# A change to a kernel

A Trainium2 kernel in raw Bass. Each change is traced through the code before it is run; then its result is given, and at the end why.

## The inputs

From the reference program:

~~~python
D_MODEL = 1024
BATCH = 1
SEQ = 1024
DEPTH = 2
DEC_BATCH = 1
DEC_SEQ = 64
PAST_LEN = 512
CHUNK = 64
HEAD_DIM = 64
SB_WIDTH = D_MODEL // 2
SB_HEADS = SB_WIDTH // HEAD_DIM
SGU_WIDTH = D_MODEL // 2
SGU_GROUPS = 8
SGU_GROUP_DIM = SGU_WIDTH // SGU_GROUPS
SGU_CHUNK = 128
QBLK = 128
IN_WIDTH = 3 * SB_WIDTH + 2 * SGU_WIDTH
MIX_WIDTH = SB_WIDTH + SGU_WIDTH
SSM_GROUP = 16
SSM_GROUPS = D_MODEL // SSM_GROUP
SSM_STATE = 64
STEP_MIN = 1e-3
STEP_MAX = 1e-1
_FFN_RAW = (8 * D_MODEL + 2) // 3
FFN_HIDDEN = ((_FFN_RAW + 255) // 256) * 256
N_AB = (DEPTH + 1) // 2
N_SSM = DEPTH // 2
RMS_EPS = 1e-6
kernel_name = 'stream_sb_gmlp_s5_step'
~~~

The reference program's inputs, by name, type and shape:

~~~text
x_prompt: float32 [1, 1024, 1024]
x_sample: float32 [1, 64, 1024]
cache_sb_k: float32 [1, 1, 512, 8, 64]
cache_sb_v: float32 [1, 1, 512, 8, 64]
state_ssm_re: float32 [1, 1, 64, 64]
state_ssm_im: float32 [1, 1, 64, 64]
norm_mix: float32 [2, 1024]
norm_ffn: float32 [2, 1024]
norm_final: float32 [1024]
ab_w_in: float32 [1, 1024, 2560]
sgu_w: float32 [1, 8, 128, 128]
sgu_b: float32 [1, 8, 128]
ab_w_out: float32 [1, 1024, 1024]
ssm_lam_re: float32 [1, 64, 64]
ssm_lam_im: float32 [1, 64, 64]
ssm_log_step: float32 [1, 64]
ssm_b_re: float32 [1, 64, 64, 16]
ssm_b_im: float32 [1, 64, 64, 16]
ssm_c_re: float32 [1, 64, 16, 64]
ssm_c_im: float32 [1, 64, 16, 64]
ssm_d: float32 [1, 1024]
ssm_w_glu: float32 [1, 1024, 2048]
ffn_w_gate: float32 [2, 1024, 2816]
ffn_w_up: float32 [2, 1024, 2816]
ffn_w_down: float32 [2, 2816, 1024]
~~~

## The kernel

This version passes the check below. Parts that the changes do not touch are left out, as marked.

~~~python
from contextlib import ExitStack
import concourse.bass as bass
from concourse import mybir
from concourse.alu_op_type import AluOpType as ALU
F32 = mybir.dt.float32
F32R = mybir.dt.float32r
ACT = mybir.ActivationFunctionType
P = 128
D = 1024
KD = D // P
SEQ, DEC = 1024, 64
T = SEQ + DEC
TILES = [(i * P, min(P, T - i * P)) for i in range((T + P - 1) // P)]
CHUNKS = [(0, 384), (384, 384), (768, 320)]
NC = len(CHUNKS)
HD = 64
HEADS = 8
SB = HEADS * HD
PAST = 512
QT, KT, VT, UT, GT = 0, 4, 8, 12, 16
# ... lines 21 to 27 left out
NCH = T // L
CW = (L + 1) * 16
# ... lines 30 to 47 left out
def build(nc, A, O):
    with ExitStack() as ctx:
        sems = {}
        def sem(name):
            if name not in sems:
                sems[name] = ctx.enter_context(nc.semaphore(name))
            return sems[name]
# ... lines 55 to 57 left out
        def plan(off, *specs):
            got = []
            for name, shape, dt in specs:
                n = 4
                for s in shape[1:]:
                    n *= s
                assert off + n <= SIZE, (name, off + n)
                got.append(nc.alloc_sbuf_tensor_at(name, shape, dt, offset=base + off))
                off += n
            return got + [off]
        ident, ones, cols, off = plan(0, ("ident", [P, P], F32), ("ones", [P, P], F32), ("cols", [P, 64], F32))
        off_a = off
        abuf, fbuf, rms, off = plan(off, ("abuf", [P, 2, 384], F32), ("fbuf", [P, 2, 384], F32), ("rms", [P, 2, 384], F32))
        raw, off_w = plan(off, ("raw", [P, 2, D], F32))
        whi, wlo, off_h = plan(off_w, ("whi", [P, 6, D], F32R), ("wlo", [P, 6, D], F32R))
        hhi, hlo, off_x = plan(off_h, ("hhi", [P, KD * T], F32R), ("hlo", [P, KD * T], F32R))
        x, off_g = plan(off_x, ("x", [P, KD * T], F32))
        gh, gl, off_end = plan(off_g, ("gh", [P, 4 * T], F32R), ("gl", [P, 4 * T], F32R))
        xin, nrow, _ = plan(off_g, ("xin", [P, 2, D], F32), ("nrow", [P, P], F32))
        zst, _ = plan(off_g, ("zst", [P, 2, T], F32))
        tokkv, oa = plan(off_a, ("tokkv", [P, 2, 9, P], F32))
        assert oa <= off_a + 3 * 3072
        zt, tok, wsr, wsT, bT, ug, mg, tri0, _ = plan(
            off_x, ("zt", [P, 2, T], F32), ("tok", [P, 2, 9, P], F32), ("wsr", [P, 8, P], F32), ("wsT", [P, 8, P], F32),
            ("bT", [P, 4, P], F32), ("ug", [P, 2, T], F32), ("mg", [P, 2, 384], F32), ("tri0", [P, P], F32))
        KCOL = T + 64 + PAST
        kS, qS, kst, oa = plan(
            off_x, ("kS", [P, 4, KCOL], F32R),
            ("qS", [P, 4, 2, T], F32R),
            ("kst", [P, T + PAST], F32))
# ... lines 88 to 93 stand in the diff
        assert oa <= off_h
        splo, _ = plan(off_raw, ("splo", [P, 4, 2, 512], F32R))
        eb, bo, co_, pb, _ = plan(off_x, ("eb", [P, 3, 8, NCH], F32), ("bo", [P, 8, 2, P], F32), ("co", [P, 8, 2, CW], F32),
                                  ("pb", [P, 2, GP, L], F32))
        assert _ <= off_g
        ct, bb, pc, sc, ek, par, pp, off_t, = plan(
            off_g + 2 * T * 4, ("ct", [P, 2, GP, 16], F32), ("bb", [P, 2, GP, 16], F32), ("pc", [P, 2, GP, L + 1], F32),
            ("sc", [P, 20, GP], F32), ("ek", [P, 2, GP, 7], F32), ("par", [P, 5, GP], F32), ("pp", [P, 4, GP], F32))
        t1, t2, _ = plan(off_t, ("t1", [P, 8 * CW], F32), ("t2", [P, 8 * CW], F32))
        assert _ <= off_end
        lt, craw, lstep, _ = plan(off_t, ("lt", [P, 5, P], F32), ("craw", [P, 2, 8, 64], F32), ("lstep", [P, 2], F32))
# ... lines 105 to 107 left out
        br, bt, zb1, oa = plan(off_w, ("br", [P, 4, 2, P], F32), ("bt", [P, 4, 2, P], F32), ("zb1", [P, T], F32))
        assert oa <= off_w + 4 * D * 4
        tm, kt, p4, _ = plan(off_w + 6 * D * 4, ("tm", [P, 2, 8, P], F32), ("kt", [P, 8, P], F32), ("p4", [P, 4, GP], F32))
        u, ca, sh, oa = plan(off_h, ("u", [P, 2, 8, NCH], F32), ("ca", [P, 3, 4, 2, CW], F32), ("sh", [P, 2, 2, 4, NCH], F32))
        assert oa <= off_h + KD * T * 4
        yp, _ = plan(off_h + KD * T * 4, ("yp", [P, KD * T], F32))
        e3, xx, v1, v2, v3, w1, w2, yy, zb0, oa = plan(
# ... lines 115 to 117 left out
        assert oa <= off_g
        zb = [zb0, zb1]
        v1, v2, v3, w1, w2 = v1[:], v2[:], v3[:], w1[:], w2[:]
        hp, _ = plan(off_g, ("hp", [P, KD * T], F32))
        fin, fout, _ = plan(off_w - 2 * D * 4 - 3072, ("fin", [P, 4, GP], F32), ("fout", [P, 4, P], F32))
        sq, _ = plan(off_g, ("sq", [P, 6, 384], F32))
        ssum, _ = plan(off_end, ("ssum", [P, NC, 384], F32))
        yf, _ = plan(off_h, ("yf", [P, KD * T], F32))
        yo, _ = plan(off_g, ("yo", [P, 2, D], F32))
        ps = ctx.enter_context(nc.psum_tensor("ps", [P, 8, 512], F32))
        zT = nc.dram_tensor("zT", [IN_TILES * P, T], F32).ap()
        kcT = nc.dram_tensor("kcT", [SB, PAST], F32).ap()
# ... lines 130 to 140 left out
        dneg = rms[:, 1, 0:P]
# ... lines 142 to 154 left out
        def load_slab(sp, t, src, i=None, b=0):
# ... lines 156 to 161 left out
        def slab_hi(act, t, left=None, count=0, i=None, b=0, per=0):
# ... lines 163 to 165 left out
            act.activation(whi[:, slot(t), :], raw[:, t % 2, :], ACT.Copy).then_inc(sem("w_hi"), 1)
        def slab_lo(pool, t, i=None, b=0):
            pool.wait_ge(sem("w_hi"), step(t + 1, i, b))
            pool.tensor_tensor(wlo[:, slot(t), :], raw[:, t % 2, :], whi[:, slot(t), :].bitcast(F32),
                               ALU.subtract).then_inc(sem("w_lo"), 1)
# ... lines 171 to 175 left out
        def eight(pe, out, s, c, ready=None):
            s0, n = CHUNKS[c]
            for k in range(KD):
                if ready:
                    ready(c, k)
                o = k * T + s0
                mm = three(pe, out[:, 0:n], s, k * P, hhi[:, o:o + n], hlo[:, o:o + n], k == 0, k == KD - 1)
            return mm
        def acc(v):
            return ps[:, 4 + v % 4, :]
        def pe_single(pe, t, i=None, b=0, ready=None):
            pe.wait_ge(sem("w_lo"), step(t + 1, i, b))
            for c in range(NC):
                v = NC * t + c
                if v >= 4:
                    pe.wait_ge(sem("acc_used"), step(v - 3, i, NC * b))
                eight(pe, acc(v), slot(t), c, ready).then_inc(sem("acc_ready"), 1)
        def pe_pair(pe, t, v0, i=None, b=0, per=0, ready=None):
            pe.wait_ge(sem("w_lo"), step(t + 2, i, b))
            for c in range(NC):
# ... lines 196 to 198 left out
                if ready:
                    s0, n = CHUNKS[c]
                    for k in range(KD):
                        ready(c, k)
                        o = k * T + s0
# ... lines 204 to 239 left out
        def add_square(pool, k, c, f):
# ... lines 241 to 247 left out
            pool.tensor_tensor(ssum[:, c, 0:n], ssum[:, c, 0:n], sqbuf(k, a)[:, 0:n], ALU.add).then_inc(sem("n_add"), 1)
# ... lines 249 to 261 left out
        def x_in(eng, c):
            last = (3, 6, 9)[c]
            eng.wait_ge(sem("xt_a"), last)
            eng.wait_ge(sem("xt_v"), last)
        def norm_act(act, k, split):
# ... lines 267 to 276 left out
            def his(c, tiles=range(KD)):
                s, n = CHUNKS[c]
                for f in tiles:
                    e = c * KD + f
                    act.wait_ge(sem("n_f"), n_units(k, e + 1))
                    act.activation(hhi[:, f * T + s:f * T + s + n], fbuf[:, e % 2, 0:n], ACT.Copy).then_inc(sem("n_hi"), 1)
# ... lines 283 to 317 left out
        def norm_pool(pool, k):
            for c, (s, n) in enumerate(CHUNKS):
                for f in range(KD):
# ... lines 321 to 323 left out
                    pool.tensor_tensor(hlo[:, o:o + n], fbuf[:, e % 2, 0:n], hhi[:, o:o + n].bitcast(F32),
                                       ALU.subtract).then_inc(sem("n_lo"), 1)
        def h_ready(k):
            return lambda eng: (lambda c, f: eng.wait_ge(sem("n_lo"), n_split(k, KD * c + f + 1)))
# ... lines 328 to 336 left out
        def ffn_sp(sp, f, skip=0):
# ... lines 338 to 354 left out
        def ffn_act(act, f, start_sem, start_count):
# ... lines 356 to 379 left out
            for c in range(NC):
                for m in range(KD):
                    act.wait_ge(sem("acc_used"), f.acc + (PARTS - 1) * KD * NC + c * KD + m + 1)
                    square(act, f.norm + 1, c, m)
                    if f.l == 1:
                        o, n = m * T + CHUNKS[c][0], CHUNKS[c][1]
                        act.activation(yf[:, o:o + n], x[:, o:o + n], ACT.Identity, scale=cols[:, 32 + m:33 + m]).then_inc(sem("yg"), 1)
        def ffn_pool(pool, f):
            def lo(v0, half, i=None):
                for c, (s, n) in enumerate(CHUNKS):
# ... lines 390 to 392 left out
                    pool.tensor_tensor(gl[:, bass.ds(o, n)], fbuf[:, v % 2, 0:n], gh[:, bass.ds(o, n)].bitcast(F32),
                                       ALU.subtract).then_inc(sem("hid_lo"), 1)
# ... lines 395 to 412 left out
        def ffn_pe(pe, f):
            def down(t, v0, h0, i=None, buf=None):
                buf = (i % 2) * (2 * T) if buf is None else buf
                pe.wait_ge(sem("w_lo"), step(t + 2, i, 6))
                for c, (s, n) in enumerate(CHUNKS):
                    pe.wait_ge(sem("hid_lo"), step(h0 + c + 1, i, 6))
                    for m in range(KD):
                        v = v0 + c * KD + m
                        pe.wait_ge(sem("acc_used"), step(v - 3, i, KD * NC))
# ... lines 422 to 437 left out
        def ffn_dve(dve, f):
# ... lines 439 to 449 left out
            def residual(v0, i=None):
                for c, (s, n) in enumerate(CHUNKS):
                    for m in range(KD):
# ... lines 453 to 455 left out
                        dve.tensor_tensor(xo, acc(v)[:, 0:n], xo, ALU.add).then_inc(sem("acc_used"), 1)
# ... lines 457 to 469 left out
        def tp_taken(eng, u):
            if u < TP_V:
                eng.wait_ge(sem("tp_used_v"), u + 1)
            else:
                eng.wait_ge(sem("tp_used_a"), u + 1 - TP_V)
        def kv_pe(pe, m, i=None, t=0):
            pe.wait_ge(sem("acc_used"), step(NC * (KT + m + 1), i, NC * 4))
# ... lines 477 to 481 left out
        def kv_act(act, m):
# ... lines 483 to 488 left out
            act.activation(tokkv[0:DEC, m % 2, 8, :], ps[0:DEC, 2, 256:384], ACT.Copy).then_inc(sem("kv_used"), 1)
# ... lines 490 to 495 left out
        def tr_sp(sp):
# ... lines 497 to 499 left out
            for j in range(4):
                for a in range(2):
                    sp.dma_start(bT[64 * a:64 * a + 64, j, :], A["sgu_b"][0, 2 * j + a:2 * j + a + 1, :].to_broadcast([64, P])
                                 ).then_inc(sem("bT_loaded"), 16)
            for n in range(8, 17):
# ... lines 505 to 520 left out
                if n >= 9:
                    m = n - 1
                    tp_taken(sp, tp_no[(m, 0 if 8 <= m < 12 else 2)])
                    cs = slice((m % 4) * P, (m % 4 + 1) * P)
# ... lines 525 to 533 left out
        def tok_free(eng, n):
            if n >= 10:
                eng.wait_ge(sem(f"tok_out{n % 2}"), 16 * ((n - 8) // 2))
            if n >= 14:
                eng.wait_ge(sem("mix_mm"), NC * (n - 13))
        def tr_pe(pe):
            pe.wait_ge(sem("ws_loaded"), 16)
            pe.wait_ge(sem("acc_used"), NC * IN_TILES)
            for g in range(8):
                mm = pe.transpose(ps[:, 6 + g // 4, (g % 4) * P:(g % 4 + 1) * P], wsr[:, g, :], ident[:])
            mm.then_inc(sem("ws_mm"), 1)
            for u, (n, b) in enumerate(tp_units):
# ... lines 546 to 549 left out
                for r in range(4 if 8 <= n < 12 else 3):
                    if 8 <= n < 12:
                        mm = pe.transpose(ps[:, u % 6, r * P:(r + 1) * P], zt[:, n % 2, r * P:(r + 1) * P], ident[:])
                    else:
                        s, w = TILES[3 * b + r]
                        mm = pe.transpose(ps[0:w, u % 6, r * P:(r + 1) * P], zt[:, n % 2, s:s + w], ident[:])
# ... lines 556 to 558 left out
        def gate_pe(pe, j):
            tp_taken(pe, tp_no[(12 + j, 2)])
            pe.wait_ge(sem("ws_t"), 8)
            for c in range(NC):
# ... lines 563 to 565 left out
                for r in range(3):
                    w = TILES[3 * c + r][1]
                    for a in range(2):
                        mm = pe.matmul(ps[64 * a:64 * a + 64, 6 + s % 2, r * P:r * P + w],
                                       tok[0:w, (12 + j) % 2, 3 * c + r, 64 * a:64 * a + 64], wsT[0:w, 2 * j + a, 0:w],
                                       start=True, stop=True, skip_group_check=True)
                mm.then_inc(sem("mix_mm"), 1)
        def tr_dve(dve):
            for u, (n, b) in enumerate(tp_units[:TP_V]):
# ... lines 575 to 582 left out
                else:
                    dve.tensor_copy(tok[0:DEC, n % 2, 8, :], ps[0:DEC, u % 6, 256:384]).then_inc(sem("tp_part"), 1)
                    dve.wait_ge(sem("tp_part"), sum(1 for m, bb in tp_units[:u + 1] if bb == 2))
# ... lines 586 to 591 left out
            for s in range(4 * NC):
                j, c = divmod(s, NC)
                s0, n = CHUNKS[c]
# ... lines 595 to 597 left out
                for r in range(3):
                    w = TILES[3 * c + r][1]
                    ins = dve.tensor_tensor(mg[:, s % 2, r * P:r * P + w], ps[:, 6 + s % 2, r * P:r * P + w], bT[:, j, 0:w], ALU.add)
# ... lines 601 to 604 left out
                dve.tensor_tensor(mg[:, s % 2, 0:n], mg[:, s % 2, 0:n], ug[:, j % 2, s0:s0 + n], ALU.mult).then_inc(sem("mix_f"), 1)
        def tr_act(act):
            for j in range(4):
# ... lines 608 to 622 left out
                for c in range(NC):
                    s = NC * j + c
                    s0, w = CHUNKS[c]
                    act.wait_ge(sem("mix_f"), 2 * s + 2)
                    o = (4 + j) * T + s0
                    act.activation(hhi[:, o:o + w], mg[:, s % 2, 0:w], ACT.Copy).then_inc(sem("mix_hi"), 1)
        def tr_pool(pool):
# ... lines 630 to 638 left out
            for s in range(4 * NC):
                j, c = divmod(s, NC)
                s0, w = CHUNKS[c]
                o = (4 + j) * T + s0
                pool.wait_ge(sem("mix_hi"), s + 1)
                pool.tensor_tensor(hlo[:, o:o + w], mg[:, s % 2, 0:w], hhi[:, o:o + w].bitcast(F32), ALU.subtract).then_inc(sem("mix_lo"), 1)
        units = []
        for pr in range(HEADS // 2):
            for q0, w, blocks in ((0, 512, range(3, -1, -1)), (512, 512, range(7, -1, -1)), (SEQ, DEC, range(4, -1, -1))):
                blocks = list(blocks)
                for b in blocks:
                    if q0 < SEQ:
                        off = max(0, b * P - q0)
                        units.append(dict(pr=pr, q0=q0, off=off, w=w - off, kc=b * P, vb=b, diag=b * P >= q0))
                    else:
                        units.append(dict(pr=pr, q0=q0, off=0, w=w, kc=SEQ if b == 4 else T + 64 + b * P,
                                          vb=8 if b == 4 else 9 + b, diag=b == 4))
                    units[-1].update(first=b == blocks[0], last=b == blocks[-1], total=w)
        NU = len(units)
        PAIR_U = NU // (HEADS // 2)
# ... lines 659 to 668 stand in the diff
            else:
                eng.wait_ge(sem("u_rest"), i + 1 - group_no[i])
        def k_load(sp, g):
            kr = slice((KT * P + g * HD), (KT * P + g * HD + HD))
            for a in range(2):
                sp.dma_start(kst[64 * a:64 * a + 64, 0:T], zT[kr, :]).then_inc(sem("k_loaded"), 16)
                sp.dma_start(kst[64 * a:64 * a + 64, T:T + PAST], kcT[g * HD:g * HD + HD, :]).then_inc(sem("k_loaded"), 16)
        def q_load(sp, g):
            for a in range(2):
                sp.dma_start(qst[64 * a:64 * a + 64, :], zT[g * HD:g * HD + HD, :]).then_inc(sem("q_loaded"), 16)
        def at_sp(sp):
            sp.wait_ge(sem("mix_lo"), 4 * NC)
            sp.wait_ge(sem("tok_out0"), 16 * 4)
# ... lines 682 to 688 stand in the diff
                    k_load(sp, g)
                    sp.wait_ge(sem("q_lo"), 2 * g)
                    q_load(sp, g)
                if g % 2 == 0:
                    pr = g // 2
                    if pr >= 2:
                        sp.wait_ge(sem("u_pv"), PAIR_U * (pr - 1))
                    cs = slice(pr * P, pr * P + P)
# ... lines 697 to 699 left out
            sp.wait_ge(sem("u_z"), NU)
            sp.dma_start(x[:], xs).then_inc(sem("x_back"), 16)
            sp.wait_ge(sem("u_pv"), NU)
        def at_pool_make(pool):
# ... lines 704 to 709 left out
            pool.memset(kS[:, :, T:T + 64].bitcast(F32), 0.0).then_inc(sem("pool"), 1)
            pool.memset(dneg, 0.0).then_inc(sem("pool"), 1)
# ... lines 712 to 714 left out
            pool.affine_select(out=dneg, in_=dneg, compare_op=ALU.is_gt, fill=NEG, base=0, pattern=[[1, P]],
                               channel_multiplier=-1).then_inc(sem("pool"), 1)
            pool.affine_select(out=esp[:, 0, 0, 0:P], in_=esp[:, 0, 0, 0:P], compare_op=ALU.is_ge, fill=0.0, base=0,
                               pattern=[[-1, P]], channel_multiplier=1).then_inc(sem("pool"), 1)
            pool.affine_select(out=esp[:, 0, 1, 0:P], in_=esp[:, 0, 1, 0:P], compare_op=ALU.is_gt, fill=0.0, base=0,
                               pattern=[[1, P]], channel_multiplier=-1).then_inc(sem("pool"), 1)
# ... lines 721 to 730 stand in the diff
                    act.wait_ge(sem("k_loaded"), 64 * (g + 1))
                    act.activation(kS[:, g % 4, 0:T], kst[:, 0:T], ACT.Copy).then_inc(sem("k_hi"), 1)
                    act.activation(kS[:, g % 4, T + 64:KCOL], kst[:, T:T + PAST], ACT.Copy).then_inc(sem("k_hi"), 1)
                else:
                    act.wait_ge(sem("q_loaded"), 32 * (g + 1))
                    for v in range(2):
                        act.activation(qS[:, g % 4, v, :], qst[:], ACT.Copy).then_inc(sem("q_hi"), 1)
            for g in range(2):
                for s in range(2):
                    prepare(g, s)
            for i in range(-LEAD, NU + 2):
                if 0 <= i < NU:
                    act.wait_ge(sem("u_t"), i + 1)
                    tb = tz[:, i % 4, :, 0:units[i]["w"]]
                    act.activation(tb, tb, ACT.Exp).then_inc(sem("u_w"), 1)
                if i >= 2 and units[i - 2]["last"]:
                    u, g = units[i - 2], group_no[i - 2]
                    act.wait_ge(sem("u_pv"), i - 1)
                    o = u["pr"] * T + u["q0"]
                    act.activation(hhi[:, o:o + u["total"]], ps[:, 6 + g % 2, 0:u["total"]], ACT.Copy).then_inc(sem("o_hi"), 1)
                n = i + LEAD
# ... lines 752 to 783 stand in the diff
                    tb = tz[:, i % 4, :, 0:w]
                    dve.wait_ge(sem("u_tri"), i + 1)
                    dve.tensor_tensor(tb, tb, ps[:, 4:6, u["off"]:u["off"] + w], ALU.subtract).then_inc(sem("u_t"), 1)
                c = i + LEAD
                if c < NU:
                    u, w = units[c], units[c]["w"]
                    tb = tz[:, c % 4, :, 0:w]
                    dve.wait_ge(sem("u_z"), c + 1)
# ... lines 792 to 808 stand in the diff
                    if n >= 2:
                        sums_used(dve, n - 2)
                    w = units[n]["w"]
                    dve.tensor_copy(sphi[:, n % 2, :, 0:w], esp[:, n % 4, :, 0:w]).then_inc(sem("u_sphi"), 1)
                if i >= 2 and units[i - 2]["last"]:
                    u, g = units[i - 2], group_no[i - 2]
                    dve.wait_ge(sem("o_hi"), g + 1)
# ... lines 816 to 824 stand in the diff
                    w = units[n]["w"]
# ... lines 826 to 836 stand in the diff
                h = 2 * (u["pr"] % 2)
                for a in range(2):
# ... lines 839 to 844 stand in the diff
                u, w = units[i], units[i]["w"]
                for a in range(2):
                    out = ps[:, 4 + a, u["off"]:u["off"] + w]
                    for j, r in enumerate((sphi[:, i % 2, a, 0:w], splo[:, i % 4, a, 0:w])):
                        mm = pe.matmul(out, mat[:], r, start=mat is tri and u["first"] and j == 0, stop=True, skip_group_check=True)
                return mm
            def values(i):
                u, g = units[i], group_no[i]
                pe.wait_ge(sem("u_w"), i + 1)
                if u["first"] and g >= 2:
                    pe.wait_ge(sem("o_lo"), g - 1)
                if pair_start(i):
                    pe.wait_ge(sem("v_loaded"), 48 * (u["pr"] + 1))
                for a in range(2):
                    out = ps[64 * a:64 * a + 64, 6 + g % 2, u["off"]:u["off"] + u["w"]]
# ... lines 860 to 866 stand in the diff
                    pe.wait_ge(sem("u_splo"), i + 1)
                    if units[i]["first"] and i:
                        pe.wait_ge(sem("u_t"), i)
                    sums(i, tri).then_inc(sem("u_tri"), 1)
                if i + LEAD < NU:
                    scores(i + LEAD)
                if i >= 1:
                    values(i - 1)
                if 0 <= i < NU and not units[i]["last"]:
# ... lines 876 to 887 left out
        def prep_pe(pe):
            pe.wait_ge(sem("par_loaded"), 16 * 4)
            pe.wait_ge(sem("step_spread"), 1)
            for n in range(5):
                mm = pe.transpose(ps[:, 4, 64 + n * GP:64 + (n + 1) * GP], lt[0:GP, n, :], ident[0:GP, 0:GP])
            mm.then_inc(sem("par_mm"), 1)
            pe.wait_ge(sem("c_loaded"), 32)
            for q in range(4):
                if q == 3:
                    pe.wait_ge(sem("ct_made"), 2)
                for t in range(4):
                    mm = pe.transpose(ps[0:64, 5 + q % 3, t * P:(t + 1) * P], craw[:, q // 2, 4 * (q % 2) + t, :], ident[:])
                mm.then_inc(sem("c_mm"), 1)
        def prep_dve_in(dve):
            dve.wait_ge(sem("step_loaded"), 16)
            dve.tensor_copy(lt[0:GP, 0, :].rearrange("j (a p) -> j a p", a=2), lstep[0:GP, :].unsqueeze(2).to_broadcast([GP, 2, 64])
# ... lines 904 to 912 left out
        def prep_act_scalars(act, part):
# ... lines 914 to 916 left out
            elif part == 1:
                act.wait_ge(sem("pd_exp"), 1)
                act.activation(S_mag, S_lrs, ACT.Exp).then_inc(sem("pa"), 1)
                act.activation(S_r8, S_lrs, ACT.Exp, scale=float(L)).then_inc(sem("pa"), 1)
# ... lines 921 to 924 left out
        def prep_dve_scalars(dve):
# ... lines 926 to 931 left out
            def cmul(outr, outi, ar, ai, br, bi, t1, t2):
                tt(t1, ar, br, ALU.mult)
                tt(t2, ai, bi, ALU.mult)
                tt(outr, t1, t2, ALU.subtract)
                tt(t1, ar, bi, ALU.mult)
                tt(t2, ai, br, ALU.mult)
                tt(outi, t1, t2, ALU.add)
# ... lines 939 to 943 left out
            own(dve.tensor_scalar(S_k, S_ang, 1.0 / TWO_PI, MAGIC, ALU.mult, ALU.add))
            own(dve.tensor_scalar(S_k, S_k, MAGIC, None, ALU.subtract))
            own(dve.scalar_tensor_tensor(S_r, S_k, -TURN[0], S_ang, ALU.mult, ALU.add))
            own(dve.scalar_tensor_tensor(S_r, S_k, -TURN[1], S_r, ALU.mult, ALU.add))
            own(dve.scalar_tensor_tensor(S_r, S_k, -TURN[2], S_r, ALU.mult, ALU.add))
            own(dve.tensor_scalar(S_r, S_r, 3.1415925, -3.1415925, ALU.min, ALU.max))
            own(dve.scalar_tensor_tensor(S_rc, S_r, -1.0, S_r, ALU.mult, ALU.max))
            dve.tensor_scalar(S_rc, S_rc, -1.0, TWO_PI / 4, ALU.mult, ALU.add).then_inc(sem("pd_ang"), 1)
# ... lines 952 to 956 left out
            for k in (1, 2, 4):
                b = [pc[:, r, :, k:k + 1].to_broadcast([P, GP, k]) for r in range(2)]
# ... lines 959 to 965 left out
            tt(S_a, S_a, S_b, ALU.add)
            own(dve.reciprocal(S_a, S_a))
            own(dve.tensor_scalar(S_nr, pc[:, 0, :, 1], 1.0, None, ALU.subtract))
            tt(S_b, S_nr, lr, ALU.mult)
            tt(S_c, pc[:, 1, :, 1], li, ALU.mult)
            tt(S_b, S_b, S_c, ALU.add)
# ... lines 972 to 974 left out
            tt(S_b, S_b, S_c, ALU.subtract)
# ... lines 976 to 978 left out
            co = [v.unsqueeze(2).to_broadcast([P, GP, 16]) for v in (S_cor, S_coi)]
# ... lines 980 to 982 left out
            tt(v1, v1, v2, ALU.subtract)
            tt(v2, bb[:, 0], co[1], ALU.mult)
            tt(v3, bb[:, 1], co[0], ALU.mult)
            tt(bb[:, 1], v2, v3, ALU.add)
# ... lines 987 to 1001 left out
        def unit(dve, own, re, im, a, b):
            own(dve.tensor_tensor(a, re, re, ALU.mult))
            own(dve.tensor_tensor(b, im, im, ALU.mult))
            own(dve.tensor_tensor(a, a, b, ALU.add))
            own(dve.tensor_scalar(a, a, -0.5, 1.5, ALU.mult, ALU.add))
# ... lines 1007 to 1009 left out
        def prep_dve_block(dve, n):
# ... lines 1011 to 1020 left out
            if kind == 0:
                own(dve.memset(eb[:, 0, :, 0:1], 1.0))
                own(dve.memset(eb[:, 1, :, 0:1], 0.0))
                for m in range(7):
                    k = 1 << m
                    er_, ei_ = eb[:, 0, :, 0:k], eb[:, 1, :, 0:k]
                    br_, bi_ = (ek[:, r, j0:j0 + 8, m:m + 1].to_broadcast([P, 8, k]) for r in range(2))
# ... lines 1028 to 1030 left out
                    tt(eb[:, 0, :, k:2 * k], v1, v2, ALU.subtract)
# ... lines 1032 to 1041 left out
            elif kind == 1:
# ... lines 1043 to 1052 left out
                dve.tensor_tensor(o_[1], v1, v2, ALU.add).then_inc(sem("prep_made"), 1)
# ... lines 1054 to 1078 left out
        def s5_sp(sp):
            for c, (s, n) in enumerate(CHUNKS):
                sp.wait_ge(sem("acc_used"), ACC_FF1 - KD * (2 - c))
# ... lines 1082 to 1138 left out
        def s5_pe(pe):
            def first(f):
# ... lines 1141 to 1160 left out
                for q in range(2):
                    for j in range(4):
                        n = 4 * q + j
                        for a in range(2):
                            mm = pe.matmul(ps[64 * a:64 * a + 64, 4 + n // 3, (n % 3) * NCH:(n % 3 + 1) * NCH],
                                           bt[:, j, q, 64 * a:64 * a + 64], u[:, f % 2, 2 * j + a, :], start=True, stop=True,
                                           skip_group_check=True)
# ... lines 1168 to 1193 left out
        def s5_act(act):
            def first(f):
# ... lines 1196 to 1204 left out
                for b in range(3):
                    n = 3 if b < 2 else 2
                    act.activation(xx[:, 3 * b * NCH:(3 * b + n) * NCH], ps[:, 4 + b, 0:n * NCH], ACT.Copy).then_inc(sem("e_X"), 1)
            def second(f):
# ... lines 1209 to 1211 left out
                for b in range(4):
                    act.activation(yy[:, f % 2].rearrange("p (h l a) n -> p a h l n", l=2, a=2)[:, b // 2, b % 2],
                                   ps[:, b, 0:2 * NCH].rearrange("p (l n) -> p l n", l=2), ACT.Copy).then_inc(sem("e_Y"), 1)
# ... lines 1215 to 1231 left out
        def s5_dve(dve):
# ... lines 1233 to 1248 left out
            def scan(f):
# ... lines 1250 to 1267 left out
                dve.tensor_tensor(v2, v2, v3, ALU.add).then_inc(sem("s_rot"), 1)
# ... lines 1269 to 1271 left out
                for q, v in enumerate((v1, v2)):
# ... lines 1273 to 1278 left out
                    dve.tensor_copy(o[:, :, P:P + 1], p4[:, q, 4 * f:4 * f + 4].unsqueeze(2)).then_inc(sem("s_sh"), 1)
                dve.wait_ge(sem("s_sh"), 2 * f + 2)
            def second(f):
                dve.wait_ge(sem(f"z_loaded{f % 2}"), 16 * (f // 2 + 1))
                dve.scalar_tensor_tensor(yp[:, f * T:(f + 1) * T].rearrange("p (n s) -> p s n", s=L),
                                         hp[:, f * T:(f + 1) * T].rearrange("p (s n) -> p s n", s=L), cols[:, 40 + f:41 + f],
                                         zb[f % 2][:].rearrange("p (s n) -> p s n", s=L), ALU.mult, ALU.add).then_inc(sem("y_f"), 1)
# ... lines 1286 to 1294 left out
        def y_split_act(act):
            for c, (s, n) in enumerate(CHUNKS):
                for f in range(KD):
                    o = f * T + s
                    act.wait_ge(sem("y_g"), NF)
                    act.activation(hhi[:, o:o + n], yp[:, o:o + n], ACT.Copy).then_inc(sem("ys_hi"), 1)
        def y_split_lo(eng, odd):
            for c, (s, n) in enumerate(CHUNKS):
                for f in range(odd, KD, 2):
                    o = f * T + s
                    eng.wait_ge(sem("ys_hi"), c * KD + f + 1)
# ... lines 1306 to 1333 left out
        def glu_dve(dve):
            dve.wait_ge(sem("x_back"), 32)
            for q in range(KD):
                for c, (s, n) in enumerate(CHUNKS):
# ... lines 1338 to 1345 left out
                    dve.tensor_tensor(xo, xo, fbuf[:, v % 2, 0:n], ALU.add).then_inc(sem("glu_res"), 1)
        def out_pe(pe):
            for tt, (s, n) in enumerate(TILES):
                c, o = tt // 3, s - CHUNKS[tt // 3][0]
                pe.wait_ge(sem("n_add"), n_adds(4, (KD - 1) * (c + 1)))
                mm = pe.matmul(ps[0:n, 0, tt:tt + 1], ssum[:, c, o:o + n], ones[:, 0:1], start=True, stop=True, skip_group_check=True)
            mm.then_inc(sem("y_sum"), 1)
            for tt, (s, n) in enumerate(TILES):
                pe.wait_ge(sem("yg"), KD * (tt // 3 + 1))
                for b in range(2):
                    if tt >= 2:
                        pe.wait_ge(sem(("yo_v", "yo_a")[b]), tt - 1)
                    for f in range(4):
                        o = (4 * b + f) * T + s
                        mm = pe.transpose(ps[0:n, 4 + (2 * tt + b) % 4, f * P:(f + 1) * P], yf[:, o:o + n], ident[:])
                    mm.then_inc(sem("yo_mm"), 1)
        RT = ((P, slice(0, 8)), (DEC, slice(8, 9)))
        def out_root(act):
            act.wait_ge(sem("y_sum"), 1)
            for n, q in RT:
                act.activation(rms[0:n, 0, q], ps[0:n, 0, q], ACT.Sqrt, bias=epsb[0:n, 0:1], scale=1.0 / D).then_inc(sem("y_root"), 1)
# ... lines 1367 to 1370 left out
        def out_take(eng, b, scaled):
            eng.wait_ge(sem("y_factor"), 2)
            for tt, (s, n) in enumerate(TILES):
                eng.wait_ge(sem("yo_mm"), 2 * tt + b + 1)
                if tt >= 2:
                    eng.wait_ge(sem(f"y_out{tt % 2}"), 16 * (tt // 2))
# ... lines 1377 to 1424 left out
        def _(pool):
            pool.memset(ident[:], 0.0).then_inc(sem("pool"), 1)
# ... lines 1427 to 1429 left out
            pool.affine_select(out=ident[:], in_=ident[:], compare_op=ALU.not_equal, fill=1.0, base=0, pattern=[[-1, P]],
                               channel_multiplier=1).then_inc(sem("ident_made"), 1)
# ... lines 1432 to 1434 left out
            def store(t, i=None, b=0):
                pool.wait_ge(sem("acc_used"), step(NC * (t + 1), i, NC * b))
                r = step(t * P, i, b * P)
                pool.dma_start(zT[bass.ds(r, P), :] if i is not None else zT[r:r + P, :], zst[:, t % 2, :]
# ... lines 1439 to 1473 left out
        def _(act):
            for tt, (s, n) in enumerate(TILES):
                act.wait_ge(sem("xt_mm"), 2 * tt + 2)
                act.activation(x3[:, 4:8, s:s + n], ps[:, (2 * tt + 1) % 4, :].rearrange("p (f n) -> p f n", f=4)[:, :, 0:n], ACT.Copy
# ... lines 1478 to 1482 left out
            for t in range(IN_TILES):
                if t + 2 < IN_TILES:
                    slab_hi(act, t + 2, "acc_ready" if t >= 2 else None, NC * (t - 1))
                if t < 3:
                    prep_act_scalars(act, t)
                if t >= 2:
                    act.wait_ge(sem(f"z_stored{t % 2}"), 16 * (t // 2))
                if 0 <= t - 2 - KT < 8:
                    act.wait_ge(sem("kv_mm"), t - 1 - KT)
# ... lines 1492 to 1498 stand in the diff
            at_act(act)
            act.wait_ge(sem("o_lo"), GROUPS)
            for t in range(-2, 8):
                slab_hi(act, SLAB_OUT + t + 2, "acc_ready" if t >= 2 else None, ACC_OUT + NC * (t - 1))
                if t >= 1:
                    for c in range(NC):
                        act.wait_ge(sem("acc_used"), ACC_OUT + NC * (t - 1) + c + 1)
                        square(act, 1, c, t - 1)
            for c in range(NC):
                act.wait_ge(sem("acc_used"), ACC_FF0 - NC + c + 1)
# ... lines 1509 to 1519 left out
            out_take(act, 1, lambda o, i, r: act.activation(o, i, ACT.Identity, scale=r))
        @block.vector
        def _(dve):
# ... lines 1523 to 1526 left out
                dve.tensor_copy(x3[:, 0:4, s:s + n], ps[:, (2 * tt) % 4, :].rearrange("p (f n) -> p f n", f=4)[:, :, 0:n]
                                ).then_inc(sem("xt_v"), 1)
            dve.wait_ge(sem("cols_made"), 1)
            prep_dve_in(dve)
            norm_dve(dve, 0, 0)
            prep_dve_scalars(dve)
            dve.wait_ge(sem("x_out"), 16)
# ... lines 1534 to 1540 stand in the diff
                for c, (s, n) in enumerate(CHUNKS):
                    v = ACC_OUT + m * NC + c
                    dve.wait_ge(sem("acc_ready"), v + 1)
                    xo = x[:, m * T + s:m * T + s + n]
                    dve.tensor_tensor(xo, acc(v)[:, 0:n], xo, ALU.add).then_inc(sem("acc_used"), 1)
            norm_dve(dve, 1, 16)
# ... lines 1547 to 1556 left out
        def _(pe):
            pe.wait_ge(sem("ident_made"), 1)
            pe.wait_ge(sem("n_loaded"), 16 * 6)
            pe.transpose(ps[:, 4, 0:48], nrow[0:48, :], ident[0:48, 0:48]).then_inc(sem("cols_mm"), 1)
            for tt, (s, n) in enumerate(TILES):
                pe.wait_ge(sem(f"x_loaded{tt % 2}"), 16 * (tt // 2 + 1))
                for b in range(2):
                    if tt >= 2:
                        pe.wait_ge(sem(("xt_v", "xt_a")[b]), tt - 1)
                    for f in range(4):
                        mm = pe.transpose(ps[:, (2 * tt + b) % 4, f * P:f * P + n], xin[0:n, tt % 2, (4 * b + f) * P:(4 * b + f + 1) * P],
                                          ident[0:n, 0:n])
# ... lines 1569 to 1584 left out
            with pe.Fori(0, 2) as i:
                for t in range(5, 9):
                    pe_single(pe, t, i, 4)
                    kv_pe(pe, t - 1 - KT, i)
# ... lines 1589 to 1624 left out
~~~

## The check

Each version is built for the chip and then run in the instruction-level simulator with its race detector on. The run must end, and the outputs must be finite and agree with the reference within bounds. A version can fail by a data race, a semaphore race, a deadlock, NaN or inf, wrong values, a read of memory that it has not written, or a refusal by the build. The simulator fills memory that was never written with NaN and refuses most reads of bytes that still belong to an earlier tile.

## Change 1, to the kernel above

~~~diff
--- before.py
+++ after.py
@@ -88,6 +88,8 @@
         assert oa <= off_end
         tri, comp, qst, oa = plan(off_a, ("tri", [P, P], F32R), ("comp", [P, P], F32R), ("qst", [P, T], F32))
         assert oa <= off_a + 2 * 3072
+        identr, dnegr, oa = plan(off_a + 2 * 3072, ("identr", [P, P], F32R), ("dnegr", [P, P], F32R))
+        assert oa <= off_a + 2 * 3072 + 1536
         off_raw = off_w - 2 * D * 4
         esp, tz, sphi, vv, oa = plan(off_raw, ("esp", [P, 4, 2, 512], F32), ("tz", [P, 4, 2, 512], F32),
                                      ("sphi", [P, 2, 2, 512], F32R), ("vv", [P, 2, 13, P], F32))
@@ -659,10 +661,7 @@
         GROUPS = sum(v["last"] for v in units)
         LEAD = 3
         group_no = {i: sum(v["last"] for v in units[:i]) for i in range(NU)}
-        diags = [sum(v["diag"] for v in units[:i]) for i in range(NU + 1)]
         prep_at = {PAIR_U * (g // 2 - 1) + 4 * (g % 2) + 2 * s + 3: (g, s) for g in range(2, HEADS) for s in range(2)}
-        def copied(i):
-            return i + 1 + diags[i + 1]
         def sums_used(eng, i):
             if units[i]["last"]:
                 eng.wait_ge(sem("u_tri"), i + 1)
@@ -682,7 +681,7 @@
             sp.wait_ge(sem("kv_out0"), 32 * 4)
             sp.wait_ge(sem("tok_out1"), 16 * 4)
             sp.wait_ge(sem("kv_out1"), 32 * 4)
-            sp.wait_ge(sem("at_made"), 2)
+            sp.wait_ge(sem("at_made"), 4)
             for g in range(HEADS):
                 if g:
                     sp.wait_ge(sem("k_lo"), 2 * g)
@@ -721,10 +720,13 @@
             pool.wait_ge(sem("pool"), POOL0 + 9)
             pool.tensor_copy(tri[:], esp[:, 0, 0, 0:P]).then_inc(sem("at_made"), 1)
             pool.tensor_copy(comp[:], esp[:, 0, 1, 0:P]).then_inc(sem("at_made"), 1)
+            pool.wait_ge(sem("ident_made"), 1)
+            pool.tensor_copy(identr[:], ident[:]).then_inc(sem("at_made"), 1)
+            pool.tensor_copy(dnegr[:], dneg).then_inc(sem("at_made"), 1)
         def pair_start(i):
             return i < NU and i % PAIR_U == 0
         def at_act(act):
-            act.wait_ge(sem("at_made"), 2)
+            act.wait_ge(sem("at_made"), 4)
             nc.scalar.preload_act_table_set("natural_log_exp_and_others")
             def prepare(g, s):
                 if s == 0:
@@ -752,32 +754,30 @@
                 if n < NU:
                     w = units[n]["w"]
                     e = esp[:, n % 4, :, 0:w]
-                    act.wait_ge(sem("u_c"), copied(n))
+                    b = 2 * (n % 2)
+                    act.wait_ge(sem("u_z"), n + 1)
                     if n >= 4:
                         sums_used(act, n - 4)
-                    act.activation(e, tz[:, n % 4, :, 0:w], ACT.Abs).then_inc(sem("u_e"), 1)
+                    act.activation(e, ps[:, b:b + 2, 0:w], ACT.Abs).then_inc(sem("u_e"), 1)
                     act.wait_ge(sem("u_e"), 3 * n + 1)
                     act.activation(e, e, ACT.Exp, scale=-1.0).then_inc(sem("u_e"), 1)
                     act.wait_ge(sem("u_e"), 3 * n + 2)
                     act.activation(e, e, ACT.Ln, bias=1.0).then_inc(sem("u_e"), 1)
                 if i in prep_at:
                     prepare(*prep_at[i])
+        def k_low(eng, g, v):
+            d0, s0, n = ((0, 0, T), (T + 64, T, PAST))[v]
+            kl = kS[64:P, g % 4, d0:d0 + n]
+            eng.tensor_tensor(kl, kst[64:P, s0:s0 + n], kl.bitcast(F32), ALU.subtract).then_inc(sem("k_lo"), 1)
+        def q_low(eng, g, v):
+            r = slice(64, P) if v == 0 else slice(0, 64)
+            ql = qS[r, g % 4, v, :]
+            eng.tensor_tensor(ql, qst[r, :], ql.bitcast(F32), ALU.subtract).then_inc(sem("q_lo"), 1)
         def at_dve(dve):
-            def prepare(g, s):
-                if s == 0:
-                    dve.wait_ge(sem("k_hi"), 2 * g + 2)
-                    for d0, s0, n in ((0, 0, T), (T + 64, T, PAST)):
-                        kl = kS[64:P, g % 4, d0:d0 + n]
-                        dve.tensor_tensor(kl, kst[64:P, s0:s0 + n], kl.bitcast(F32), ALU.subtract).then_inc(sem("k_lo"), 1)
-                else:
-                    dve.wait_ge(sem("q_hi"), 2 * g + 2)
-                    for v in range(2):
-                        r = slice(64, P) if v == 0 else slice(0, 64)
-                        ql = qS[r, g % 4, v, :]
-                        dve.tensor_tensor(ql, qst[r, :], ql.bitcast(F32), ALU.subtract).then_inc(sem("q_lo"), 1)
             for g in range(2):
-                for s in range(2):
-                    prepare(g, s)
+                dve.wait_ge(sem("k_hi"), 2 * g + 2)
+                k_low(dve, g, 0)
+                k_low(dve, g, 1)
             for i in range(-LEAD, NU + 2):
                 if 0 <= i < NU:
                     u, w = units[i], units[i]["w"]
@@ -792,17 +792,13 @@
                     if c >= 4:
                         dve.wait_ge(sem("u_pv"), c - 3)
                     b = 2 * (c % 2)
-                    dve.tensor_scalar(tb, ps[:, b:b + 2, 0:w], HD ** -0.5, None, ALU.mult).then_inc(sem("u_c"), 1)
-                    if u["diag"]:
-                        dve.wait_ge(sem("u_c"), c + 1 + diags[c])
-                        dw = min(P, w)
-                        tb = tz[:, c % 4, :, 0:dw]
-                        dve.tensor_tensor(tb, tb, dneg[:, 0:dw].unsqueeze(1).to_broadcast([P, 2, dw]), ALU.add).then_inc(sem("u_c"), 1)
+                    dve.tensor_copy(tb, ps[:, b:b + 2, 0:w]).then_inc(sem("u_c"), 1)
                 n = i + 2
                 if 0 <= n < NU:
                     w = units[n]["w"]
                     e = esp[:, n % 4, :, 0:w]
                     dve.wait_ge(sem("u_e"), 3 * n + 3)
+                    dve.wait_ge(sem("u_c"), n + 1)
                     dve.scalar_tensor_tensor(e, tz[:, n % 4, :, 0:w], 0.0, e, ALU.max, ALU.add).then_inc(sem("u_sp"), 1)
                 if 0 <= n < NU:
                     dve.wait_ge(sem("u_sp"), n + 1)
@@ -816,9 +812,11 @@
                     o, m = u["pr"] * T + u["q0"], u["total"]
                     dve.tensor_tensor(hlo[:, o:o + m], ps[:, 6 + g % 2, 0:m], hhi[:, o:o + m].bitcast(F32), ALU.subtract
                                       ).then_inc(sem("o_lo"), 1)
-                if i - 1 in prep_at:
-                    prepare(*prep_at[i - 1])
         def at_pool(pool):
+            for g in range(2):
+                pool.wait_ge(sem("q_hi"), 2 * g + 2)
+                q_low(pool, g, 0)
+                q_low(pool, g, 1)
             for i in range(-LEAD, NU):
                 n = i + 2
                 if 0 <= n < NU:
@@ -826,11 +824,21 @@
                     pool.wait_ge(sem("u_sphi"), n + 1)
                     pool.tensor_tensor(splo[:, n % 4, :, 0:w], esp[:, n % 4, :, 0:w], sphi[:, n % 2, :, 0:w].bitcast(F32),
                                        ALU.subtract).then_inc(sem("u_splo"), 1)
+                for v in range(2):
+                    if i - 1 - v in prep_at:
+                        g, s = prep_at[i - 1 - v]
+                        if s == 0:
+                            pool.wait_ge(sem("k_hi"), 2 * g + 2)
+                            k_low(pool, g, v)
+                        else:
+                            pool.wait_ge(sem("q_hi"), 2 * g + 2)
+                            q_low(pool, g, v)
         def at_pe(pe):
             def scores(i):
                 u = units[i]
                 if i >= 2:
-                    pe.wait_ge(sem("u_c"), copied(i - 2))
+                    pe.wait_ge(sem("u_c"), i - 1)
+                    pe.wait_ge(sem("u_e"), 3 * i - 5)
                 if pair_start(i):
                     pe.wait_ge(sem("k_lo"), 4 * (u["pr"] + 1))
                     pe.wait_ge(sem("q_lo"), 4 * (u["pr"] + 1))
@@ -839,6 +847,9 @@
                     q = u["q0"] + u["off"]
                     out = ps[:, 2 * (i % 2) + a, 0:u["w"]]
                     pe.matmul(out, kS[:, h + a, u["kc"]:u["kc"] + P], qS[:, h + a, 0, q:q + u["w"]], start=True, stop=False)
+                    if u["diag"]:
+                        dw = min(P, u["w"])
+                        pe.matmul(out[:, 0:dw], identr[:], dnegr[:, 0:dw], start=False, stop=False, skip_group_check=True)
                     mm = pe.matmul(out, kS[:, h + a, u["kc"]:u["kc"] + P], qS[:, h + a, 1, q:q + u["w"]], start=False, stop=True)
                 mm.then_inc(sem("u_z"), 1)
             def sums(i, mat):
@@ -860,7 +871,7 @@
                     mm = pe.matmul(out, vv[:, u["pr"] % 2, u["vb"], 64 * a:64 * a + 64], tz[:, i % 4, a, 0:u["w"]],
                                    start=u["first"], stop=True, skip_group_check=True)
                 mm.then_inc(sem("u_pv"), 1)
-            pe.wait_ge(sem("at_made"), 2)
+            pe.wait_ge(sem("at_made"), 4)
             pe.wait_ge(sem("mix_f"), 8 * NC)
             for i in range(-LEAD, NU + 1):
                 if 0 <= i < NU:
@@ -1492,7 +1503,10 @@
                 for c, (s, n) in enumerate(CHUNKS):
                     v = NC * t + c
                     act.wait_ge(sem("acc_ready"), v + 1)
-                    act.activation(zst[:, t % 2, s:s + n], acc(v)[:, 0:n], ACT.Copy).then_inc(sem("acc_used"), 1)
+                    if t < KT:
+                        act.activation(zst[:, t % 2, s:s + n], acc(v)[:, 0:n], ACT.Identity, scale=HD ** -0.5).then_inc(sem("acc_used"), 1)
+                    else:
+                        act.activation(zst[:, t % 2, s:s + n], acc(v)[:, 0:n], ACT.Copy).then_inc(sem("acc_used"), 1)
                 if 0 <= t - 1 - KT < 8:
                     kv_act(act, t - 1 - KT)
             tr_act(act)
@@ -1534,7 +1548,7 @@
             for n in range(12):
                 prep_dve_block(dve, n)
             tr_dve(dve)
-            dve.wait_ge(sem("at_made"), 2)
+            dve.wait_ge(sem("at_made"), 4)
             at_dve(dve)
             dve.wait_ge(sem("x_back"), 16)
             for m in range(KD):
~~~

### Trace

1. Hunks in order.
 - `plan`: new `identr`, `dnegr` at `off_a + 2 * 3072`, 512 bytes each per partition.
 - Units: `diags` and `copied` are removed.
 - `at_sp`, `at_act`, `at_pe` and the DVE wait for `at_made` 4 instead of 2. Pool makes two more copies.
 - `at_act`: Abs reads `ps[:, b:b + 2, 0:w]` (banks 0-1 or 2-3) after `u_z`, where it read `tz` after `u_c`.
 - `at_dve`: prepares only `k_low` for g = 0, 1. The copy into `tz` has no scale and no mask add. A `u_c` wait is added before the max.
 - `at_pool`: all `q_low`, and `k_low` from g = 2.
 - `scores`: waits on `u_c` and `u_e`, and an added mask matmul.
 - Projection ACT: tiles t < 4 are scaled by `HD ** -0.5`.

2. Space. `abuf`, `fbuf` and `rms` take 3072 bytes each. `identr` and `dnegr` lie at 6144..7168 from `off_a`. `qst` ends at 1024 + 4352 = 5376, and `dneg = rms[:, 1, 0:P]` begins at 6144 + 1536 = 7680. The three are disjoint. `tokkv` slot 1 covers 4608..9216, so it overlaps the new tiles. It also overlaps `dneg`, which the same Pool routine clears earlier; the waits before that clearing are in left-out lines 704-709. Later `rms` use by norm 1 follows the output projection, after attention's last score.

3. Are `identr` and `dnegr` written before they are read? Pool waits `POOL0 + 9` before any of the four copies. The former DVE reader of `dneg` got its order through the same wait and `at_made`, so that count covers the `dneg` select. `ident_made` is waited for as well. PE waits for `at_made` 4, and only Pool increments it, four times. Both operands are SBUF F32R tiles written as such, like `tri`.

4. Is the mask the same? The matmul gives `identr.T @ dnegr`, which is `dnegr[m, n]`, on columns 0:dw. The select keeps 0 where n - p > 0, the orientation the old add used. For the decode diagonal dw = 64, and rows 64..127 are masked since n < 64. The first score matmul has `start=True`, the next two `start=False`, so the mask accumulates within one group per bank. Unmasked columns receive zero. The value of NEG is left out; the old add used it too.

5. Is the scale applied once? `t < KT` is t = 0..3, the query tiles. `q_load` reads zT rows 0..511, exactly those. The factor 1/8 is a power of two, so the hi/lo split is unchanged apart from exponent. The old `tensor_scalar` multiply is gone. The masking constant is not scaled, as before.

6. Preparation counts. There are 4 + 8 + 5 = 17 units per pair. `prep_at` gives g = 2: i = 3, 5; g = 3: 7, 9; g = 4: 20, 22; g = 7 ends at 43. Pool does half v at prep + 1 + v, so the last half comes at 45, inside `range(-LEAD, NU)` with NU = 68. `k_lo` takes four increments from DVE, then Pool. Could the two engines' increments mix? Pool's first `k_low` needs `k_hi` 6, hence load g = 2, which SP issues after `k_lo` 4. All DVE increments precede it. `q_lo` comes from Pool alone.

7. Deadlock? `scores(17)` is issued at PE i = 14 and needs `k_lo` 8 and `q_lo` 8. The last half is Pool i = 11, behind `u_sphi` 14. Unit 13 has its scores at PE i = 10, its Abs at ACT i = 10, and its hi copy at DVE i = 11, which also needs `scores(14)`, issued at PE i = 11. None needs PE i = 14. ACT i = 7 needs key load 3, behind `k_lo` 6 from Pool i = 5, behind `u_sphi` 8; unit 7 passed ACT at i = 4. In the prologue, load of q for g = 1 waits `q_lo` 2, which Pool gives after ACT's `q_hi` 2. No cycle appears in these trips.

8. Buffer reuse. `scores(i)` overwrites banks of unit i - 2. `u_c` ≥ i - 1 means its copy is done; `u_e` ≥ 3i - 5 = 3(i - 2) + 1 means its Abs is done, since `u_e` has three ACT increments per unit. For i = 2 the values are 1 and 1. `tz` slot c % 4 is rewritten after `u_pv` c - 3, so after `values(c - 4)`. `esp` keeps its `sums_used(act, n - 4)`. The max reads `tz` after the new `u_c` n + 1 wait. All of these hold.

9. The removed wait. Formerly ACT waited `u_c` and read SBUF, so only DVE read the score banks. Now, for unit n, ACT does `act.wait_ge(sem("u_z"), n + 1)` then `act.activation(e, ps[:, b:b + 2, 0:w], ACT.Abs)`. DVE does `dve.wait_ge(sem("u_z"), c + 1)` then `dve.tensor_copy(tb, ps[:, b:b + 2, 0:w])`, with the same b for c = n. Does anything order these two?

10. Trip by trip. Unit 0: both are released by `u_z` = 1, both read banks 0 and 1, all 128 partitions, 512 columns in range. ACT at i = -3 has no earlier unit to wait for; DVE at i = -3 likewise. ACT's next wait on DVE is `u_t`, and DVE's next wait on ACT is `u_e` 3n + 3, both after the two reads. Middle, unit 20: banks 0 and 1 again. ACT first passes `u_t` 18 and `sums_used(16)`; DVE first passes `u_tri` 18 and `u_pv` 17. These concern older units and leave the two reads of unit 20 unordered. Last, unit 67: banks 2 and 3, the same.

11. Does read against read matter? No bytes change, so values alone would not be hurt by an ordinary memory model. The Trainium skill's PSUM page, however, says that two engines in one bank and quadrant at once raise a collision, that ScalarE read against VectorE read is included, and that colliding readers mostly get wrong data. It asks for a semaphore guard by bank and quadrant. No printed line provides one between these two reads.

12. Remaining places. ACT Abs and DVE copy from PSUM are legal for those engines; Pool touches only SBUF in `k_low` and `q_low`. `kst` and `qst` are reloaded only after `k_lo` and `q_lo` 2g, which cover the moved readers.

13. Weighing. Arithmetic, space, counts and progress all hold in the printed lines. The one open fault is the unordered pair of PSUM reads on the same banks, met first at unit 0 and repeated for all 68 units. Both reads are released by the same increment, so overlap is the expected schedule. The forecast is a PSUM bank conflict between ScalarE and VectorE; the doubt left is whether the detector counts two reads.

Verdict before the run: it fails with a data race (chance of passing: 42 in 100).

### Result

The version failed with a data race.

~~~text
PsumBankConflict: PSUM bank conflict (core 0): Activation READ(ps) and the earlier DVE READ(ps) both use PSUM bank 0, partitions 0-31, and nothing orders them: the earlier instruction is DVE instruction #568 and engine Activation is only synchronized with DVE instructions through #567.
Prior Instruction I-5292 : DVE TensorCopy wait:S[u_z]>=1 out=[dt.float32@tz_84_set:[[4096, 128], [512, 2], [1, 128]]] in=[dt.float32@ps_set:[[4096, 128], [512, 2], [1, 128]]]  update:S[u_c]++1
Current Instruction I-2488 : ACT Activation wait:S[u_z]>=1 out=[dt.float32@esp_83_set:[[4096, 128], [512, 2], [1, 128]]] in=[dt.float32@ps_set:[[4096, 128], [512, 2], [1, 128]], 0, 1, 0] func=ActivationFunctionType.Abs  update:S[u_e]++1
~~~

## Trying a fix

Steps 9 to 11 found this fault. The message is unit 0: Activation's Abs I-2488 and DVE's TensorCopy I-5292 (#568) both wait only `u_z` 1 and read bank 0. ACT is synchronized through #567; it must wait for the copy's own `u_c`.

~~~diff
--- before.py
+++ after.py
@@ -756,5 +756,5 @@
                     e = esp[:, n % 4, :, 0:w]
                     b = 2 * (n % 2)
-                    act.wait_ge(sem("u_z"), n + 1)
+                    act.wait_ge(sem("u_c"), n + 1)
                     if n >= 4:
                         sums_used(act, n - 4)
~~~

DVE raises `u_c` once per unit, so count n + 1 puts Abs after that unit's copy and, through it, after the scores. The copy of unit i + 3 precedes the DVE wait on `u_e` for unit i + 2, so no cycle appears. `scores` still waits for both readers. The remaining risk is a hidden second fault, in the Pool preparation or the left-out waits before the new tiles. Chance of passing: 85 in 100.

The patched version failed with a data race.

~~~text
RaceCondition: Serialization hazard (Pool instruction with Q7 core 4 reading SBUF partitions 64-79 then Pool instruction with Q7 core 0 reading SBUF partitions 64-79): the earlier instruction is Pool instruction #123 and engine Pool is only synchronized with Pool instructions through #121 when the current instruction issues; two Q7 cores both reading, or both writing, the same 16 SBUF partitions at the same time can corrupt data and hang the Pool engine (seen on trn2 hardware). Make the Pool engine wait for the earlier instruction's completion before it issues the current one.
Earlier instruction:
I-1139 :  PL TensorTensor wait:S[u_sphi]>=7 out=[dt.float32r@splo_87_set+2048:[[4096, 128], [512, 2], [1, 384]]] in=[dt.float32@esp_83_set+2048:[[4096, 128], [512, 2], [1, 384]], dt.float32@sphi_85_set:[[2048, 128], [512, 2], [1, 384]]] op=AluOpType.subtract  update:S[u_splo]++1
[cut]
~~~

### A second try, on top of the first

The first fault is gone; one that it hid now shows. The earlier instruction is unit 6's `splo` subtract (`u_sphi` 7, width 384), issued at Pool i = 4. There `prep_at[3]` gives (2, 0), so `k_low(pool, 2, 0)` follows it. Its text is cut, but core 0 on partitions 64-79 fits its start at 64; the full-width subtract has core 4 there. Pool is synchronized through #121 and the subtract is #123. The change's move of these halves to Pool set it off. Every half starting at 64 needs waits on both sides: `u_splo` i + 3 before it, and its own `k_lo` or `q_lo` count 2g + v + 1 before the next subtract. The prologue is ordered by `q_hi` 2 before, and by `q_lo` 4 through `u_z` and `u_sphi` after.

~~~diff
--- before.py
+++ after.py
@@ -828,10 +828,13 @@
                     if i - 1 - v in prep_at:
                         g, s = prep_at[i - 1 - v]
+                        pool.wait_ge(sem("u_splo"), n + 1)
                         if s == 0:
                             pool.wait_ge(sem("k_hi"), 2 * g + 2)
                             k_low(pool, g, v)
+                            pool.wait_ge(sem("k_lo"), 2 * g + v + 1)
                         else:
                             pool.wait_ge(sem("q_hi"), 2 * g + 2)
                             q_low(pool, g, v)
+                            pool.wait_ge(sem("q_lo"), 2 * g + v + 1)
         def at_pe(pe):
             def scores(i):
~~~

All three waits count instructions already issued, so they cannot close a cycle. `u_splo` reaches n + 1 after unit n; `k_lo` holds two increments per key, the first four from DVE, and `q_lo` two per query. At most one half falls in an iteration. Both neighbours of each half starting at 64 are then complete or held back. What remains is a fault beyond this point, or one resting on left-out lines. Chance of passing: 85 in 100.

The patched version passed the check.

The pass confirms that both faults are cured in the simulator; it was not run on a chip. ACT still reads PSUM, but its read can no longer overlap DVE's copy of the same unit. More order than needed remains: `q_low` with v = 1 starts at partition 0, where its cores match the subtract's, so its two new waits protect nothing, and the `u_c` wait before the max is now implied by `u_e`. The first patched version tested the `u_c` wait before Abs by itself; no run tested the three Pool waits apart.

## Why change 1 failed

Two rules decide. The Trainium skill's PSUM page asks that two engines on one bank and quadrant be ordered, reads against reads included. In the passing kernel ACT waited `copied(n)` and read `tz`, so no ACT read of the score banks stood beside DVE's copy.

The second rule is in the second message: two Q7 cores must not both read, or both write, the same 16 partitions at once. A Pool instruction counts its cores from its operand's start partition, and issuing in order does not make the earlier one finish. Before the change these halves ran on DVE, so this mix of starts did not arise in the attention loop.

A chip could be harmed too, where the accesses overlap in time: the page measured ScalarE-read with VectorE-read colliding, with mostly wrong data for the readers, and the message reports the Pool hazard as seen on trn2 hardware.

The trace in hindsight. The forecast was right, by the real cause of the first failure. Steps 9 to 11 decided it.

False: step 10, "512 columns in range" for unit 0. Block 3 has off = 384, so w = 512 - 384 = 128, as the message prints; the banks and partitions are right.

False: step 13, "The one open fault". The second run showed another, between Pool's own instructions. Step 12 checked which memory `k_low` and `q_low` touch and when their sources are reloaded, not which core serves a half that starts at partition 64.

The first result settles step 13's doubt: the detector does count two reads. Step 2 rests on left-out lines for the clearing of `dneg`, and step 4 on the unprinted NEG. The changed scaling, the mask matmul and, with the added Pool waits, the Pool preparation also stand in the patched version, which passed in the simulator.

To carry over. When a change makes a second engine access a PSUM bank, check that semaphores order the two engines wherever they share a bank and quadrant, even if both only read. When it moves work on part of the partitions to Pool, check whether another Q7 core serves the same 16 partitions in any Pool instruction that may still be running.
